# A change to a kernel

A Trainium2 kernel in raw Bass for eight cores. Each change is traced through the code before it is run; then its result is given, and at the end why.

## The inputs

From the reference program:

~~~python
D_MODEL = 2048
BATCH = 4
SEQ = 2048
DEPTH = 1
DEC_BATCH = 128
DEC_SEQ = 4
PAST_LEN = 8192
HEAD_DIM = 64
ATTN_WIDTH = D_MODEL // 2
N_HEADS = ATTN_WIDTH // HEAD_DIM
N_KV_HEADS = max(1, N_HEADS // 8)
GROUP = N_HEADS // N_KV_HEADS
WINDOW = 128
BLOCK = 128
GMLP_WIDTH = D_MODEL - ATTN_WIDTH
GMLP_HEADS = 8
GMLP_HEAD_DIM = GMLP_WIDTH // GMLP_HEADS
CHUNK = 128
D_FF = 4 * D_MODEL
NUM_BUCKETS = 32
MAX_DISTANCE = 128
EPS = 1e-6
Q_COLS = N_HEADS * HEAD_DIM
KV_COLS = N_KV_HEADS * HEAD_DIM
IN_COLS = Q_COLS + 2 * KV_COLS + 2 * GMLP_WIDTH
SPLITS = (Q_COLS, Q_COLS + KV_COLS, Q_COLS + 2 * KV_COLS, Q_COLS + 2 * KV_COLS + GMLP_WIDTH)
def setup_inputs(seed: int = 0) -> dict:
    key = jax.random.key(seed)
    ks = jax.random.split(key, 24)
    f32 = jnp.float32
    def nrm(k, shape, scale):
        return jax.random.normal(k, shape, f32) * scale
    cw = min(WINDOW, PAST_LEN)
    d_s = D_MODEL ** -0.5
    return {
        'x_prompt': nrm(ks[0], (BATCH, SEQ, D_MODEL), 1.0),
        'x_sample': nrm(ks[1], (DEC_BATCH, DEC_SEQ, D_MODEL), 1.0),
        'cache_k': nrm(ks[2], (DEPTH, DEC_BATCH, cw, N_KV_HEADS, HEAD_DIM), 1.0),
        'cache_v': nrm(ks[3], (DEPTH, DEC_BATCH, cw, N_KV_HEADS, HEAD_DIM), 1.0),
        'c_prompt': nrm(ks[4], (BATCH, D_MODEL), 1.0),
        'c_sample': nrm(ks[5], (DEC_BATCH, D_MODEL), 1.0),
        'rel_bias_table': nrm(ks[6], (NUM_BUCKETS, N_HEADS), 0.5),
        'w_ada': nrm(ks[7], (DEPTH, D_MODEL, 6 * D_MODEL), 0.5 * d_s),
        'b_ada': nrm(ks[8], (DEPTH, 6 * D_MODEL), 0.02),
        'g_pre_mix': 1.0 + nrm(ks[9], (DEPTH, D_MODEL), 0.05),
        'w_in': nrm(ks[10], (DEPTH, D_MODEL, IN_COLS), d_s),
        'attn_sinks': nrm(ks[11], (DEPTH, N_HEADS), 1.0),
        'gmlp_v_gain': 1.0 + nrm(ks[12], (DEPTH, GMLP_HEADS, GMLP_HEAD_DIM), 0.05),
        'gmlp_w_s': nrm(ks[13], (DEPTH, GMLP_HEADS, CHUNK, CHUNK), CHUNK ** -0.5),
        'gmlp_b_s': 1.0 + nrm(ks[14], (DEPTH, GMLP_HEADS, CHUNK), 0.05),
        'g_attn_out': 1.0 + nrm(ks[15], (DEPTH, ATTN_WIDTH), 0.05),
        'g_gmlp_out': 1.0 + nrm(ks[16], (DEPTH, GMLP_WIDTH), 0.05),
        'w_out': nrm(ks[17], (DEPTH, D_MODEL, D_MODEL), d_s),
        'g_post_mix': 1.0 + nrm(ks[18], (DEPTH, D_MODEL), 0.05),
        'g_pre_ff': 1.0 + nrm(ks[19], (DEPTH, D_MODEL), 0.05),
        'w_ff1': nrm(ks[20], (DEPTH, D_MODEL, D_FF), d_s),
        'w_ff2': nrm(ks[21], (DEPTH, D_FF, D_MODEL), D_FF ** -0.5),
        'g_post_ff': 1.0 + nrm(ks[22], (DEPTH, D_MODEL), 0.05),
    }
~~~

## The kernel

This version passes the check below. Parts that the changes do not touch are left out, as marked.

~~~python
import math
import numpy as np
import concourse.bass as bass
import concourse.mybir as mybir
from concourse.bass_utils import run_bass_kernel_spmd
F32 = mybir.dt.float32
BF16 = mybir.dt.bfloat16
AF = mybir.ActivationFunctionType
ALU = mybir.AluOpType
AX = mybir.AxisListType
NCORES = 8
D = 2048
TP, TS, TH = 1024, 64, 128
TM = TP + TS
TT = TM + TH
GROUPS = [(0, 512), (512, 512), (1024, 64)]
EPS = 1e-6
NEG = -30000.0
UNITW = 4096
SBUF_BASE = 16512
def build_program():
    nc = bass.Bass("TRN2", target_bir_lowering=False)
    def din(name, shape):
        return nc.dram_tensor(name, list(shape), F32, kind="ExternalInput").ap()
    def dout(name, shape):
        return nc.dram_tensor(name, list(shape), F32, kind="ExternalOutput").ap()
# ... lines 27 to 48 left out
    wff1_d = din("wff1_u", [32, 128, UNITW])
    wff2_d = din("wff2_u", [32, 128, UNITW])
    yT = dout("yT", [D, TM])
# ... lines 52 to 54 left out
    a_dr_t = nc.dram_tensor("a_scr", [16, 383], F32)
    a_dr = a_dr_t.ap()
    x1_dr = nc.dram_tensor("x1_scr", [D, TM], F32).ap()
    def sem(name):
        return nc.alloc_semaphore(name)
    def sb(name, off, shape, dt=F32):
        n = 1
        for s in shape:
            n *= s
        t = nc.alloc_sbuf_tensor_at(name, [128, n], dt, offset=SBUF_BASE + 4 * off).ap()
        if len(shape) == 2:
            t = t.rearrange("p (a b) -> p a b", a=shape[0])
        elif len(shape) == 3:
            t = t.rearrange("p (a b c) -> p a b c", a=shape[0], b=shape[1])
        return t
    ident_f = sb("ident_f", 0, [128])
    ident_b = sb("ident_b", 128, [128], BF16)
    ones_b = sb("ones_b", 192, [128], BF16)
# ... lines 73 to 80 left out
    cf = sb("cf", 2880, [16, 17])
# ... lines 82 to 85 left out
    ring = [sb("ring%d" % i, 3600 + 2048 * i, [UNITW], BF16) for i in range(4)]
    HT = sb("HT", 11792, [16, TT], BF16)
    RBC = sb("RBC", 21520, [TT])
    XT = sb("XT", 22736, [16, TT])
# ... lines 90 to 118 left out
    QT = sb("QT", 29736, [8, TM], BF16)
    KT = sb("KT", 34088, [TT], BF16)
    GUT = sb("GUT", 34696, [8, TM], BF16)
    KOUT = sb("KOUT", 39048, [192])
    GV = sb("GV", 39240, [9, 1024], BF16)
    V = sb("V", 43848, [10, 128], BF16)
# ... lines 125 to 127 left out
    GVOUT = sb("GVOUT", 44488, [1024])
    VOUT = sb("VOUT", 45512, [2, 128])
# ... lines 130 to 133 left out
    MT = sb("MT", 11792, [16, TM], BF16)
    RA = sb("RA", 21520, [TM])
# ... lines 136 to 138 left out
    SQA = [sb("SQA%d" % i, 49096 + 128 * i, [256], BF16) for i in range(2)]
    st2 = [sb("st2_%d" % i, 49352 + 16 * i, [16]) for i in range(3)]
    Vn = sb("Vn", 44488, [16, 128], BF16)
    QS = sb("QS", 45512, [16, 32], BF16)
    SS2 = [sb("SS2_%d" % i, 45768 + 528 * i, [4, 132]) for i in range(2)]
    Ps = [sb("Ps%d" % i, 46824 + 264 * i, [4, 132], BF16) for i in range(2)]
    PTS = sb("PTS", 47352, [4, 32], BF16)
    PTN = sb("PTN", 47416, [4, 32], BF16)
    sst = [sb("sst%d" % i, 47480 + 32 * i, [32]) for i in range(2)]
    SQS = sb("SQS", 47544, [512], BF16)
    GO = [sb("GO%d" % i, 44488 + 512 * i, [4, 128]) for i in range(2)]
    SQG = [sb("SQG%d" % i, 45512 + 256 * i, [4, 128], BF16) for i in range(3)]
    RG = sb("RG", 46288, [TM])
    OT = sb("OT", 22736, [16, TM])
# ... lines 153 to 163 left out
    H2T = sb("H2T", 11792, [16, TM], BF16)
    W2G = [sb("W2G%d" % i, o, [2, 2048], BF16) for i, o in enumerate((7696, 9744, 20496, 49872))]
    W2H = [sb("W2H%d" % i, 11792 + 2048 * i, [2, 2048], BF16) for i in range(4)]
    ACC = sb("ACC", 22736, [16, TM])
    HID = sb("HID", 40144, [16, TM], BF16)
    rl = [sb("rl%d" % i, 48848 + 512 * i, [512]) for i in range(2)]
    sqf = [sb("sqf%d" % i, 40144 + 544 * i, [TM], BF16) for i in range(2)]
    RB4 = sb("RB4", 41232, [TM])
    yo = [sb("yo%d" % i, 42320 + 1088 * i, [TM]) for i in range(3)]
    xf = [sb("xf%d" % i, 45584 + 1088 * i, [TM]) for i in range(3)]
    ftm = [sb("ftm%d" % i, 48848 + 1088 * i, [TM]) for i in range(2)]
    fts = sb("fts", 51024, [64])
    ps = [nc.alloc_psum_tensor("ps%d" % i, [128, 512], F32).ap() for i in range(8)]
    ada_order = [u for i in range(8) for u in (i, 8 + i)] + list(range(16, 48))
    U_WI, U_ADA2, U_WO, U_W1 = 16, 30, 62, 70
    def slot_of(U):
        return U % 4 if U < U_W1 else (U - U_W1) % 2
    def loads_of(U):
        return U // 4 + 1 if U < U_W1 else 18 + (U - U_W1) // 2 + 1
# ... lines 183 to 185 left out
    ld_ring = [sem("ld_ring%d" % i) for i in range(4)]
# ... lines 187 to 198 left out
    st_k, st_v, st_gv, st_y = sem("st_k"), sem("st_v"), sem("st_gv"), sem("st_y")
# ... lines 200 to 209 left out
    wo_mm, wo_a, wo_b, wo_o, wo_sq, wo_ss, wo_rb = (sem("wo_mm"), sem("wo_a"), sem("wo_b"), sem("wo_o"), sem("wo_sq"),
                                                    sem("wo_ss"), sem("wo_rb"))
    rb2_a, rb3_v, rb3_a = sem("rb2_a"), sem("rb3_v"), sem("rb3_a")
    ld_xc, rs_d, x1_sq, x1_ss, st_x1 = [sem("ld_xc%d" % i) for i in range(3)], sem("rs_d"), sem("x1_sq"), sem("x1_ss"), sem("st_x1")
    md_x, md_s, md_d, md_a = sem("md_x"), sem("md_s"), sem("md_d"), sem("md_a")
    ld_w2 = [sem("ld_w2_%d" % i) for i in range(4)]
    f1_mm, f1_a, f1_v, f2_mm, f2_a, f2_v = sem("f1_mm"), sem("f1_a"), sem("f1_v"), sem("f2_mm"), sem("f2_a"), sem("f2_v")
    ff_sq, ff_ss, rb4_v, rb4_a = sem("ff_sq"), sem("ff_ss"), sem("rb4_v"), sem("rb4_a")
    ld_xf, fr_d = [sem("ld_xf%d" % i) for i in range(3)], sem("fr_d")
    st_yo = [sem("st_yo%d" % i) for i in range(3)]
    SSG = [(0, 512), (512, 512), (1024, 192)]
    FM = [("q", c) for c in range(8)] + [("k", 0)] + [("gu", h) for h in range(8)]
    FMG = [(ci, kind, idx, o, n) for ci, (kind, idx) in enumerate(FM)
           for (o, n) in GROUPS + ([(TM, TH)] if kind == "k" else [])]
    NFM = len(FMG)
    TILES = [(t_ * 128, 128) for t_ in range(8)] + [(TP, TS)]
    VTILES = TILES + [(TM, TH)]
    G_KOUT = [g for g, f in enumerate(FMG) if f[1] == "k" and f[3] in (512, 1024)]
    G_GV, G_V = NFM, NFM + 36
    NIN = G_V + 10
    G_VOUT = [G_V + 7, G_V + 8]
    ATT = [(qb, m) for qb in range(8) for m in range(4)]
    def seg(s):
        return modT[:, s * 16:(s + 1) * 16, :]
    def gbc(i):
        return gT[:, i * 16:(i + 1) * 16].unsqueeze(2).broadcast_to([128, 16, 17])
    def bt(ap):
        return ap.rearrange("p (b t) -> p b t", t=4)
    def pair(ap):
        return ap.rearrange("p (a b) -> p a b", a=2)
    def att_dv(idx):
        return 2 * idx + min(idx, 4)
    def sp(e):
# ... lines 243 to 247 left out
        for kc in range(16):
# ... lines 249 to 253 left out
        for b_ in range(16):
            e.dma_start(out=mrep[b_ * 4:(b_ + 1) * 4, :, :], in_=wsT_d[0:4, :, 0:4]).then_inc(ld_mrep, 16)
        e.dma_start(out=bsr[0:1], in_=bs_d.rearrange("o (h i) -> o h i", h=8)).then_inc(ld_bs, 16)
        e.dma_start(out=vgain, in_=vgain_d.partition_broadcast(128)).then_inc(ld_vg, 16)
# ... lines 258 to 285 left out
        for b_ in range(16):
            e.dma_start(out=Vn[0:4, b_, :], in_=V[b_ * 4:(b_ + 1) * 4, 8, :]).then_inc(ld_vn, 16)
        for kc in range(16):
            if kc == 0:
# ... lines 290 to 293 left out
        e.wait_ge(f2_mm, 384)
        for kc in range(16):
            if kc >= 3:
                e.wait_ge(fr_d, 4 * (kc - 3) + 4)
            if kc == 0:
                e.wait_ge(st_x1, 256)
            e.dma_start(out=xf[kc % 3], in_=x1_dr[kc * 128:(kc + 1) * 128, :]).then_inc(ld_xf[kc % 3], 16)
# ... lines 301 to 303 left out
        for i in range(3):
            e.wait_ge(st_yo[i], 16 * len(range(i, 16, 3)))
    def last_group(u):
        return max(g for g, f in enumerate(FMG) if f[0] // 2 == u)
    def pool(e):
        def ring_load(U, src):
            e.dma_start(out=ring[slot_of(U)], in_=src, max_dma_last_dim=4096).then_inc(ld_ring[slot_of(U)], 16)
        def ada_load(n):
            if n >= 48:
                return
            if 4 <= n < 16 or n >= 20:
                e.wait_ge(ada_mm, n - 3)
            elif n >= 16:
                e.wait_ge(in_mm, (G_GV + 18, G_GV + 27, G_V, NIN)[n - 16])
            ring_load(n if n < 16 else U_ADA2 + n - 16, wada_d[ada_order[n]])
        def wi_load(n):
            if n >= 14:
                return
            if n < 4:
                e.wait_ge(ada_mm, 13 + n)
            elif n < 13:
                e.wait_ge(in_mm, last_group(n - 4) + 1)
            else:
                e.wait_ge(in_mm, G_GV + 9)
            ring_load(U_WI + n, wfm_d[n] if n < 9 else wtm_d[n - 9])
        def wo_load(n):
            if n >= 8:
                return
            if n < 4:
                e.wait_ge(ada_mm, 45 + n)
            else:
                e.wait_ge(wo_mm, 12 * (n - 3))
            ring_load(U_WO + n, wout_d[n])
        def w1_load(u):
            if u < 2:
                e.wait_ge(wo_mm, 84 + 12 * u)
            else:
                e.wait_ge(f1_mm, 6 * (u - 1))
            ring_load(U_W1 + u, wff1_d[u])
        def w2_load(g):
            if g == 0:
                e.wait_ge(md_d, 16)
                e.wait_ge(md_a, 16)
            elif g < 7:
                e.wait_ge(f2_mm, 48 * g)
            else:
                e.wait_ge(f1_mm, 192)
            for uu in range(4):
                dst = W2G[uu] if g < 7 else W2H[uu]
                e.dma_start(out=dst.rearrange("p a b -> p (a b)"), in_=wff2_d[g * 4 + uu],
                            max_dma_last_dim=4096).then_inc(ld_w2[uu], 16)
# ... lines 355 to 361 left out
        e.wait_ge(mod_a, 16)
        e.dma_start(out=KcT.rearrange("p a b -> p (a b)"), in_=ckT_d, max_dma_last_dim=4096).then_inc(ld_kc, 16)
        e.dma_start(out=Vc.rearrange("p a b -> p (a b)"), in_=cv_d, max_dma_last_dim=4096).then_inc(ld_vc, 16)
        for n in range(3, 12):
            wi_load(n)
# ... lines 367 to 375 left out
        for t in range(35):
            idx = t - 2
            if 0 <= idx < 32:
# ... lines 379 to 382 left out
                e.wait_ge(att_x, idx + 1)
                e.tensor_tensor(stb[:, 12:16], stb[:, 4:8], stb[:, 8:12], ALU.add).then_inc(att_p, 1)
                e.wait_ge(att_p, 4 * idx + 2)
                e.tensor_tensor(stb[:, 12:16], stb[:, 12:16], mone, ALU.pow).then_inc(att_p, 1)
# ... lines 387 to 396 left out
        for it in range(48):
            m, (o, n) = it // 3, GROUPS[it % 3]
            if it % 6 == 0:
                wo_load(it // 6 + 3)
            e.wait_ge(wo_b, it + 1)
            e.tensor_tensor(OT[:, m, o:o + n], ta[it % 2][:, 0:n], tb[it % 2][:, 0:n], ALU.add).then_inc(wo_o, 1)
        for u in range(4):
            w1_load(u)
        nw1 = 4
        for g in range(8):
            w2_load(g)
            while nw1 < min(10 + 4 * g, 32):
                w1_load(nw1)
                nw1 += 1
    def dve(e):
        def ada_evict(n, bank):
            u = ada_order[n]
            e.wait_ge(ada_mm, n + 1)
            e.tensor_tensor(modT[:, 2 * u:2 * u + 2, :], pair(ps[bank][:, 0:34]),
                            badaT[:, 2 * u:2 * u + 2].unsqueeze(2).broadcast_to([128, 2, 17]), ALU.add).then_inc(ada_ev, 1)
            if n in (23, 39, 47):
                e.wait_ge(ada_ev, n + 1)
            if n == 23:
                e.tensor_tensor(cm, seg(2), gbc(1), ALU.mult).then_inc(cst2, 1)
            if n == 39:
                e.scalar_tensor_tensor(a2, seg(4), 1.0, gbc(2), ALU.add, ALU.mult).then_inc(cst2, 1)
            if n == 47:
                e.tensor_tensor(cf, seg(5), gbc(3), ALU.mult).then_inc(cst2, 1)
        e.wait_ge(ld_c, 80)
        e.tensor_copy(ident_b, ident_f).then_inc(cst_v, 1)
        e.memset(ones_b, 1.0).then_inc(cst_v, 1)
        e.wait_ge(ssx_mm, 16)
        for gi, (o, n) in enumerate(SSG):
# ... lines 430 to 600 left out
        def rg_scale(ti):
            o, n = TILES[ti]
            e.wait_ge(gm_ss, 2 * ti + 2)
            e.tensor_scalar(RG[:, o:o + n], ps[6][:, 0:n], 1.0 / 1024, EPS, ALU.mult, ALU.add).then_inc(gm_rg, 1)
        for ti, (o, n) in enumerate(TILES):
# ... lines 606 to 624 left out
        for it in range(48):
# ... lines 626 to 633 left out
        for gi, (o, n) in enumerate(GROUPS):
# ... lines 635 to 637 left out
        for kc in range(16):
# ... lines 639 to 652 left out
        for gi, (o, n) in enumerate(GROUPS):
# ... lines 654 to 656 left out
        for kc in range(16):
# ... lines 658 to 668 left out
            e.tensor_tensor(bt(H2T[:, kc, TP:TM]), bt(tmpsb),
                            modT[:, 48 + kc, 1:17].unsqueeze(2).broadcast_to([128, 16, 4]), ALU.add).then_inc(md_d, 1)
        def ffn1_square(g):
            for G in range(24 * g, 24 * g + 24):
                hs, (o, n) = (G // 3) % 16, GROUPS[G % 3]
                e.wait_ge(f1_a, G + 1)
                if g >= 2:
                    e.wait_ge(f2_mm, 48 * (g - 1))
                e.tensor_tensor(HID[:, hs, o:o + n], rl[G % 2][:, 0:n], rl[G % 2][:, 0:n], ALU.mult).then_inc(f1_v, 1)
        ffn1_square(0)
        for g in range(8):
            if g < 7:
                ffn1_square(g + 1)
            if g >= 1:
                for G in range(48 * g, 48 * g + 48):
                    m, (o, n) = (G // 3) % 16, GROUPS[G % 3]
                    e.wait_ge(f2_mm, G + 1)
                    if g == 1:
                        e.wait_ge(f2_a, G - 48 + 1)
                    else:
                        e.wait_ge(f2_v, G - 96 + 1)
                    e.tensor_tensor(ACC[:, m, o:o + n], ps[f2_bank(G)][:, 0:n], ACC[:, m, o:o + n], ALU.add).then_inc(f2_v, 1)
        e.wait_ge(ff_ss, 16)
        for gi, (o, n) in enumerate(GROUPS):
            e.tensor_scalar(RB4[:, o:o + n], ps[gi][:, 0:n], 1.0 / D, EPS, ALU.mult, ALU.add).then_inc(rb4_v, 1)
        e.wait_ge(rb4_a, 2)
        e.wait_ge(cst2, 3)
        e.wait_ge(f2_v, 336)
        for kc in range(16):
            x_, t_, y_ = xf[kc % 3], ftm[kc % 2], yo[kc % 3]
            k = 4 * kc
            if kc >= 1:
                e.wait_ge(fr_d, k)
            e.tensor_tensor(t_, ACC[:, kc, :], RB4, ALU.mult).then_inc(fr_d, 1)
            e.wait_ge(fr_d, k + 1)
            e.wait_ge(ld_xf[kc % 3], 16 * (kc // 3 + 1))
            if kc >= 3:
                e.wait_ge(st_yo[kc % 3], 16 * (kc // 3))
            e.scalar_tensor_tensor(y_[:, 0:TP], t_[:, 0:TP], cf[:, kc, 0:1], x_[:, 0:TP], ALU.mult, ALU.add).then_inc(fr_d, 1)
            e.tensor_tensor(bt(fts), bt(t_[:, TP:TM]), cf[:, kc, 1:17].unsqueeze(2).broadcast_to([128, 16, 4]),
                            ALU.mult).then_inc(fr_d, 1)
            e.wait_ge(fr_d, k + 3)
            e.tensor_tensor(y_[:, TP:TM], fts, x_[:, TP:TM], ALU.add).then_inc(fr_d, 1)
    def act(e):
        def rsqrt(ap, done, at=0):
            e.activation(ap, ap, AF.Ln).then_inc(done, 1)
            e.wait_ge(done, at + 1)
            e.activation(ap, ap, AF.Exp, scale=-0.5).then_inc(done, 1)
        e.wait_ge(ld_cT, 16)
        e.activation(siluT, cT, AF.Silu).then_inc(silu_ok, 1)
        for kc in range(16):
            e.wait_ge(ld_x[kc], 16)
            if kc >= 2:
                e.wait_ge(ssx_mm, kc - 1)
            e.activation(sqx[kc % 2], XT[:, kc, :], AF.Square).then_inc(sq_x, 1)
        e.wait_ge(rbc_v, 3)
        rsqrt(RBC, rbc_a)
        for kc in range(16):
# ... lines 727 to 741 left out
        for it in range(36):
# ... lines 743 to 752 left out
        for ti, (o, n) in enumerate(VTILES):
# ... lines 754 to 784 left out
        def samp_exp(grp):
            S, P, st = SS2[grp % 2], Ps[grp % 2], sst[grp % 2]
            e.wait_ge(sm_d, 8 * grp + 4)
            if grp >= 2:
                e.wait_ge(sm_t, grp - 1)
            for l in range(4):
                i = e.activation(P[0:32, l, :], S[0:32, l, :], AF.Exp, bias=st[0:32, l:l + 1],
                                 accum_out=st[0:32, 4 + l:5 + l])
            i.then_inc(sm_a, 1)
            e.wait_ge(sm_d, 8 * grp + 5)
            e.activation(st[0:32, 8:12], st[0:32, 8:12], AF.Exp).then_inc(sm_a, 1)
# ... lines 796 to 808 left out
        for it in range(18):
# ... lines 810 to 816 left out
        for it in range(48):
# ... lines 818 to 824 left out
        for kc in range(16):
            e.wait_ge(rs_d, 4 * kc + 4)
            if kc >= 2:
                e.wait_ge(x1_ss, kc - 1)
            e.activation(sq1[kc % 2], OT[:, kc, :], AF.Square).then_inc(x1_sq, 1)
            e.dma_start(out=x1_dr[kc * 128:(kc + 1) * 128, :], in_=OT[:, kc, :]).then_inc(st_x1, 16)
        e.wait_ge(rb3_v, 3)
        rsqrt(RB3, rb3_a)
        for kc in range(16):
            e.wait_ge(md_x, kc + 1)
            e.activation(H2T[:, kc, 0:TP], tmpb[kc % 2][:, 0:TP], AF.Identity, bias=modT[:, 48 + kc, 0:1],
                         scale=a2[:, kc, 0:1]).then_inc(md_a, 1)
        def ffn1_relu(g):
            for G in range(24 * g, 24 * g + 24):
                n = GROUPS[G % 3][1]
                e.wait_ge(f1_mm, G + 1)
                if G >= 2:
                    e.wait_ge(f1_v, G - 1)
                e.activation(rl[G % 2][:, 0:n], ps[f1_bank(G)][:, 0:n], AF.Relu).then_inc(f1_a, 1)
        e.wait_ge(md_d, 16)
        e.wait_ge(md_a, 16)
        ffn1_relu(0)
        for g in range(8):
            if g < 7:
                ffn1_relu(g + 1)
            if g == 0:
                e.wait_ge(st_x1, 256)
                for G in range(48):
                    m, (o, n) = G // 3, GROUPS[G % 3]
                    e.wait_ge(f2_mm, G + 1)
                    e.activation(ACC[:, m, o:o + n], ps[f2_bank(G)][:, 0:n], AF.Identity).then_inc(f2_a, 1)
        e.wait_ge(f2_mm, 384)
        for m in range(16):
            e.wait_ge(f2_v, 288 + 3 * (m + 1))
            if m >= 2:
                e.wait_ge(ff_ss, m - 1)
            e.activation(sqf[m % 2], ACC[:, m, :], AF.Square).then_inc(ff_sq, 1)
        e.wait_ge(rb4_v, 3)
        rsqrt(RB4, rb4_a)
        for kc in range(16):
            e.wait_ge(fr_d, 4 * kc + 4)
            e.dma_start(out=yT[kc * 128:(kc + 1) * 128, :], in_=yo[kc % 3]).then_inc(st_yo[kc % 3], 16)
    def f1_seq(G):
        g = G // 24
        return G if g == 0 else 24 + (g - 1) * 72 + G % 24
    def f2_seq(G):
        g = G // 48
        return 24 + g * 72 + (24 if g < 7 else 0) + G % 48
    def f1_bank(G):
        return f1_seq(G) % 8
    def f2_bank(G):
        return f2_seq(G) % 8
    FFN_SEQ = {f1_seq(G): (1, G) for G in range(192)} | {f2_seq(G): (2, G) for G in range(384)}
    def pe(e):
        def ada_unit(n, bank):
            U = n if n < 16 else U_ADA2 + n - 16
            w = ring[slot_of(U)].rearrange("p (k j c) -> p k j c", k=16, j=2)
            e.wait_ge(ld_ring[slot_of(U)], 16 * loads_of(U))
            if 2 <= n < 16:
                e.wait_ge(ada_ev, n - 1)
            elif n >= 16:
                e.wait_ge(ada_ev, n)
            for j in range(2):
                for kc in range(16):
                    i = e.matmul(ps[bank][:, j * 17:(j + 1) * 17], w[:, kc, j, :], siluT[:, kc, :], start=kc == 0, stop=kc == 15)
            i.then_inc(ada_mm, 1)
        e.wait_ge(cst_v, 2)
        for kc in range(16):
# ... lines 893 to 901 left out
        def in_bank(g):
            if g == 0:
                e.wait_ge(rbc_v, 3)
            if g == 3:
                e.wait_ge(tab_v, 4)
            if g == 6:
                e.wait_ge(ada_ev, 16)
            if g >= 8:
                e.wait_ge(in_ev, g - 7)
            if g - 8 in G_KOUT:
                e.wait_ge(kout_v, G_KOUT.index(g - 8) + 1)
            return ps[g % 8]
        e.wait_ge(mod_d, 16)
        e.wait_ge(mod_a, 16)
        for g, (ci, kind, idx, o, n) in enumerate(FMG):
            U = U_WI + ci // 2
# ... lines 918 to 923 left out
        for u in range(5):
            U = U_WI + 9 + u
# ... lines 926 to 949 left out
        def att_transpose(idx):
            ptb = ps[4].bitcast(BF16)
            e.wait_ge(att_p, 4 * idx + 4)
            if idx >= 1:
                e.wait_ge(att_cp, idx)
            for s in range(4):
                for kb in range(2):
                    i = e.transpose(ptb[:, (2 * s + kb) * 128:(2 * s + kb + 1) * 128], Pb[idx % 3][:, s, kb * 128:(kb + 1) * 128], ident_b)
            i.then_inc(att_tr, 1)
# ... lines 959 to 971 left out
        def att_sumsq(idx):
            qb, m = ATT[idx]
            e.wait_ge(att_o, idx + 1)
            if m == 0 and qb >= 1:
                e.wait_ge(att_ra, qb)
            for j in range(2):
                i = e.matmul(ps[6][:, 0:128], ones_b, SQA[idx % 2][:, j * 128:(j + 1) * 128], start=m == 0 and j == 0,
                             stop=m == 3 and j == 1)
            i.then_inc(att_fin, 1)
# ... lines 981 to 995 left out
        def samp_qk(grp):
            if grp >= 2:
                e.wait_ge(sm_d, 8 * (grp - 2) + 2)
            for l in range(4):
                b_, kvh = 2 * grp + l // 2, l % 2
                hp, base = slice(kvh * 64, kvh * 64 + 64), (l // 2) * 256
                bank, lh = ps[(grp % 2) * 2 + kvh], QS[kvh * 64:kvh * 64 + 64, b_, :]
                e.matmul(bank[0:32, base:base + 128], lh, KcT[hp, b_, :], start=True, stop=True)
                i = e.matmul(bank[0:32, base + 128:base + 132], lh, KT[hp, TP + b_ * 4:TP + b_ * 4 + 4], start=True, stop=True)
                if l >= 2:
                    i.then_inc(sm_s, 1)
# ... lines 1007 to 1038 left out
        def gm_sumsq(it):
            ti, hh = it // 2, it % 2
            n = TILES[ti][1]
            e.wait_ge(gm_sq, it + 1)
            if hh == 0:
                if ti == 0:
                    e.wait_ge(smo_ra, 1)
                else:
                    e.wait_ge(gm_rg, ti)
            for h4 in range(4):
                i = e.matmul(ps[6][:, 0:n], ones_b, SQG[it % 3][:, h4, 0:n], start=hh == 0 and h4 == 0, stop=hh == 1 and h4 == 3)
            i.then_inc(gm_ss, 1)
        e.wait_ge(gv_o, 36)
        e.wait_ge(ws_v, 8)
        for ti, (o, n) in enumerate(TILES):
# ... lines 1054 to 1074 left out
        def wo_sumsq(it):
            m, gi, n = it // 3, it % 3, GROUPS[it % 3][1]
            e.wait_ge(wo_sq, it + 1)
            e.matmul(ps[5 + gi][:, 0:n], ones_b, sqo[it % 3][:, 0:n], start=m == 0, stop=m == 15).then_inc(wo_ss, 1)
# ... lines 1079 to 1081 left out
        for it in range(48):
            m, (o, n) = it // 3, GROUPS[it % 3]
            U = U_WO + m // 2
            w = ring[slot_of(U)].rearrange("p (k j c) -> p k j c", k=16, j=2)
            e.wait_ge(ld_ring[slot_of(U)], 16 * loads_of(U))
            for h in range(2):
                k = 2 * it + h
                if k >= 5:
                    if h == 0:
                        e.wait_ge(wo_b, (k - 6) // 2 + 1)
                    else:
                        e.wait_ge(wo_a, (k - 5) // 2 + 1)
                for kc in range(8 * h, 8 * h + 8):
                    i = e.matmul(ps[k % 5][:, 0:n], w[:, kc, m % 2, :], MT[:, kc, o:o + n], start=kc == 8 * h, stop=kc == 8 * h + 7)
                i.then_inc(wo_mm, 1)
            if it >= 2:
                wo_sumsq(it - 2)
        wo_sumsq(46)
        wo_sumsq(47)
        e.wait_ge(wo_b, 48)
        for kc in range(16):
            e.wait_ge(x1_sq, kc + 1)
# ... lines 1104 to 1106 left out
        def ffn_bank(s):
            if s >= 8:
                k, G = FFN_SEQ[s - 8]
                if k == 1:
                    e.wait_ge(f1_a, G + 1)
                elif G < 48:
                    e.wait_ge(f2_a, G + 1)
                else:
                    e.wait_ge(f2_v, G - 48 + 1)
            return ps[s % 8]
        def ffn1(g):
            for G in range(24 * g, 24 * g + 24):
                j, (o, n) = G // 3, GROUPS[G % 3]
                U = U_W1 + j // 2
                w = ring[slot_of(U)].rearrange("p (k j c) -> p k j c", k=16, j=2)
                e.wait_ge(ld_ring[slot_of(U)], 16 * loads_of(U))
                pt = ffn_bank(f1_seq(G))
                for kc in range(16):
                    i = e.matmul(pt[:, 0:n], w[:, kc, j % 2, :], H2T[:, kc, o:o + n], start=kc == 0, stop=kc == 15)
                i.then_inc(f1_mm, 1)
        def ffn2(g):
            e.wait_ge(f1_v, 24 * (g + 1))
            W = W2G if g < 7 else W2H
            for G in range(48 * g, 48 * g + 48):
                m, (o, n) = (G // 3) % 16, GROUPS[G % 3]
                pt = ffn_bank(f2_seq(G))
                for k8 in range(8):
                    if G == 48 * g and k8 % 2 == 0:
                        e.wait_ge(ld_w2[k8 // 2], 16 * (g + 1))
                    i = e.matmul(pt[:, 0:n], W[k8 // 2][:, k8 % 2, m * 128:(m + 1) * 128], HID[:, (g * 8 + k8) % 16, o:o + n],
                                 start=k8 == 0, stop=k8 == 7)
                i.then_inc(f2_mm, 1)
# ... lines 1139 to 1141 left out
        for g in range(8):
            if g < 7:
                ffn1(g + 1)
            ffn2(g)
        e.wait_ge(f2_v, 336)
        for m in range(16):
            e.wait_ge(ff_sq, m + 1)
            for gi, (o, n) in enumerate(GROUPS):
                i = e.matmul(ps[gi][:, 0:n], ones_b, sqf[m % 2][:, o:o + n], start=m == 0, stop=m == 15)
            i.then_inc(ff_ss, 1)
# ... lines 1152 to 1158 left out
def _t5_bucket_np(n):
    n = np.maximum(n, 0)
    nf = np.maximum(n, 1).astype(np.float32)
    large = 16 + (np.log(nf / np.float32(16)) / np.float32(math.log(8.0)) * np.float32(16)).astype(np.int32)
    large = np.minimum(large, 31)
    return np.where(n < 16, n, large)
def _units_kjc(w, nu):
    return np.ascontiguousarray(w.reshape(16, 128, nu, 2, 128).transpose(2, 1, 0, 3, 4).reshape(nu, 128, UNITW))
_PROGRAM = {}
def kernel(x_prompt, x_sample, cache_k, cache_v, c_prompt, c_sample, rel_bias_table, w_ada, b_ada,
# ... lines 1169 to 1191 left out
    for kc in range(16):
# ... lines 1193 to 1200 left out
    wff2_u = np.ascontiguousarray(np.asarray(w_ff2, f32)[0].reshape(32, 2, 128, 2048).transpose(0, 2, 1, 3).reshape(32, 128, UNITW))
    def fm16(g):
        return np.asarray(g, f32).reshape(16, 128).T
# ... lines 1204 to 1268 left out
~~~

## The check

Each version is built for the chip and then run in the instruction-level simulator with its race detector on. The run must end, and the outputs must be finite and agree with the reference within bounds. A version can fail by a data race, a semaphore race, a deadlock, NaN or inf, wrong values, a read of memory that it has not written, or a refusal by the build. The simulator fills memory that was never written with NaN and refuses most reads of bytes that still belong to an earlier tile.

## Change 1, to the kernel above

~~~diff
--- before.py
+++ after.py
@@ -162,24 +162,24 @@
     tmpb = [sb("tmpb%d" % i, 48912 + 1088 * i, [TM]) for i in range(2)]
     tmpsb = sb("tmpsb", 51088, [64])
     H2T = sb("H2T", 11792, [16, TM], BF16)
-    W2G = [sb("W2G%d" % i, o, [2, 2048], BF16) for i, o in enumerate((7696, 9744, 20496, 49872))]
-    W2H = [sb("W2H%d" % i, 11792 + 2048 * i, [2, 2048], BF16) for i in range(4)]
+    FSLOT = [7696, 9744, 3600, 5648, 20496, 49872]
+    fring = [sb("fring%d" % i, o, [UNITW], BF16) for i, o in enumerate(FSLOT)]
     ACC = sb("ACC", 22736, [16, TM])
     HID = sb("HID", 40144, [16, TM], BF16)
     rl = [sb("rl%d" % i, 48848 + 512 * i, [512]) for i in range(2)]
-    sqf = [sb("sqf%d" % i, 40144 + 544 * i, [TM], BF16) for i in range(2)]
-    RB4 = sb("RB4", 41232, [TM])
-    yo = [sb("yo%d" % i, 42320 + 1088 * i, [TM]) for i in range(3)]
-    xf = [sb("xf%d" % i, 45584 + 1088 * i, [TM]) for i in range(3)]
-    ftm = [sb("ftm%d" % i, 48848 + 1088 * i, [TM]) for i in range(2)]
-    fts = sb("fts", 51024, [64])
+    x1a = sb("x1a", 11792, [8, TM])
+    x1b = sb("x1b", 40144, [4, TM])
+    x1c = sb("x1c", 48848, [4, TM])
+    x1t = [x1a[:, i, :] for i in range(8)] + [x1b[:, i, :] for i in range(4)] + [x1c[:, i, :] for i in range(4)]
+    sqf = [sb("sqf%d" % i, 20496 + 256 * i, [512], BF16) for i in range(3)]
+    RB4 = sb("RB4", 21264, [TM])
     ps = [nc.alloc_psum_tensor("ps%d" % i, [128, 512], F32).ap() for i in range(8)]
     ada_order = [u for i in range(8) for u in (i, 8 + i)] + list(range(16, 48))
-    U_WI, U_ADA2, U_WO, U_W1 = 16, 30, 62, 70
+    U_WI, U_ADA2, U_WO = 16, 30, 62
     def slot_of(U):
-        return U % 4 if U < U_W1 else (U - U_W1) % 2
+        return U % 4
     def loads_of(U):
-        return U // 4 + 1 if U < U_W1 else 18 + (U - U_W1) // 2 + 1
+        return U // 4 + 1
     ld_c = sem("ld_c")
     ld_x = [sem("ld_x%d" % i) for i in range(16)]
     ld_cT = sem("ld_cT")
@@ -212,11 +212,11 @@
     rb2_a, rb3_v, rb3_a = sem("rb2_a"), sem("rb3_v"), sem("rb3_a")
     ld_xc, rs_d, x1_sq, x1_ss, st_x1 = [sem("ld_xc%d" % i) for i in range(3)], sem("rs_d"), sem("x1_sq"), sem("x1_ss"), sem("st_x1")
     md_x, md_s, md_d, md_a = sem("md_x"), sem("md_s"), sem("md_d"), sem("md_a")
-    ld_w2 = [sem("ld_w2_%d" % i) for i in range(4)]
+    ld_f = [sem("ld_f%d" % i) for i in range(6)]
     f1_mm, f1_a, f1_v, f2_mm, f2_a, f2_v = sem("f1_mm"), sem("f1_a"), sem("f1_v"), sem("f2_mm"), sem("f2_a"), sem("f2_v")
     ff_sq, ff_ss, rb4_v, rb4_a = sem("ff_sq"), sem("ff_ss"), sem("rb4_v"), sem("rb4_a")
-    ld_xf, fr_d = [sem("ld_xf%d" % i) for i in range(3)], sem("fr_d")
-    st_yo = [sem("st_yo%d" % i) for i in range(3)]
+    ld_res, fr_u, fr_s, fr_v, fr_p = sem("ld_res"), sem("fr_u"), sem("fr_s"), sem("fr_v"), sem("fr_p")
+    fr_f, fr_c, fr_cp = sem("fr_f"), sem("fr_c"), sem("fr_cp")
     SSG = [(0, 512), (512, 512), (1024, 192)]
     FM = [("q", c) for c in range(8)] + [("k", 0)] + [("gu", h) for h in range(8)]
     FMG = [(ci, kind, idx, o, n) for ci, (kind, idx) in enumerate(FM)
@@ -229,6 +229,35 @@
     NIN = G_V + 10
     G_VOUT = [G_V + 7, G_V + 8]
     ATT = [(qb, m) for qb in range(8) for m in range(4)]
+    TAIL = [(0, 512), (512, 384), (896, 192)]
+    CBLK = [(0, 8), (8, 12), (12, 16)]
+    LAG = 4
+    FSEQ = [(1, G) for G in range(24)]
+    for g_ in range(8):
+        if g_ < 7:
+            FSEQ += [(1, G) for G in range(24 * (g_ + 1), 24 * (g_ + 2))]
+        FSEQ += [(2, G) for G in range(48 * g_, 48 * (g_ + 1))]
+    FBANK, FPREV, last_in = {}, {}, {}
+    for s_, key in enumerate(FSEQ):
+        b_ = s_ % 8 if key < (2, 336) else (key[1] - 336) % 6
+        FBANK[key], FPREV[key] = b_, last_in.get(b_)
+        last_in[b_] = key
+        if key == (2, 335):
+            SS_PREV = [last_in[6], last_in[7]]
+    F_W1, F_W2, FUNITS = {}, {}, []
+    for g_ in range(-1, 8):
+        if g_ < 7:
+            for u_ in range(4 * (g_ + 1), 4 * (g_ + 2)):
+                F_W1[u_] = len(FUNITS)
+                FUNITS.append((1, u_))
+        if g_ >= 0:
+            for u_ in range(4 * g_, 4 * (g_ + 1)):
+                F_W2[u_] = len(FUNITS)
+                FUNITS.append((2, u_))
+    def f2_job(G):
+        if G < 336:
+            return (G // 3) % 16, GROUPS[G % 3]
+        return (G - 336) % 16, TAIL[(G - 336) // 16]
     def seg(s):
         return modT[:, s * 16:(s + 1) * 16, :]
     def gbc(i):
@@ -239,6 +268,16 @@
         return ap.rearrange("p (a b) -> p a b", a=2)
     def att_dv(idx):
         return 2 * idx + min(idx, 4)
+    def c_add(e, m0, m1, x1, x0, done, at):
+        o = TAIL[2][0]
+        k = m1 - m0
+        pr, sa = ACC[:, m0:m1, o:TP], ACC[:, m0:m1, TP:TM]
+        e.tensor_tensor(pr, pr, RB4[:, o:TP].unsqueeze(1).broadcast_to([128, k, TP - o]), ALU.mult).then_inc(done, 1)
+        e.tensor_tensor(sa, sa, RB4[:, TP:TM].unsqueeze(1).broadcast_to([128, k, TS]), ALU.mult).then_inc(done, 1)
+        e.wait_ge(done, at + 1)
+        e.tensor_tensor(pr, pr, x1[:, x0:x0 + k, o:TP], ALU.add).then_inc(done, 1)
+        e.wait_ge(done, at + 2)
+        e.tensor_tensor(sa, sa, x1[:, x0:x0 + k, TP:TM], ALU.add).then_inc(done, 1)
     def sp(e):
         e.dma_start(out=ident_f, in_=ident_d).then_inc(ld_c, 16)
         e.dma_start(out=gT, in_=gT_d).then_inc(ld_c, 16)
@@ -291,18 +330,37 @@
             if kc >= 3:
                 e.wait_ge(rs_d, 4 * (kc - 3) + 4)
             e.dma_start(out=xc[kc % 3], in_=xT[kc * 128:(kc + 1) * 128, 0:TM]).then_inc(ld_xc[kc % 3], 16)
-        e.wait_ge(f2_mm, 384)
-        for kc in range(16):
-            if kc >= 3:
-                e.wait_ge(fr_d, 4 * (kc - 3) + 4)
-            if kc == 0:
-                e.wait_ge(st_x1, 256)
-            e.dma_start(out=xf[kc % 3], in_=x1_dr[kc * 128:(kc + 1) * 128, :]).then_inc(ld_xf[kc % 3], 16)
+        e.wait_ge(st_x1, 256)
+        e.wait_ge(f1_mm, 192)
+        for kc in range(8):
+            e.dma_start(out=x1t[kc], in_=x1_dr[kc * 128:(kc + 1) * 128, :]).then_inc(ld_res, 16)
+        e.wait_ge(f2_mm, 336)
+        e.wait_ge(f1_v, 192)
+        for kc in range(8, 16):
+            e.dma_start(out=x1t[kc], in_=x1_dr[kc * 128:(kc + 1) * 128, :]).then_inc(ld_res, 16)
+        for ti in range(2):
+            o, n = TAIL[ti]
+            for m in range(16):
+                if ti == 0:
+                    e.wait_ge(fr_p, m + 1)
+                elif m % 2 == 0:
+                    e.wait_ge(fr_p, 16 + m // 2 + 1)
+                else:
+                    e.wait_ge(fr_v, m // 2 + 1)
+                e.dma_start(out=yT[m * 128:(m + 1) * 128, o:o + n], in_=ACC[:, m, o:o + n]).then_inc(st_y, 16)
+        o, n = TAIL[2]
+        for blk, (m0, m1) in enumerate(CBLK):
+            if blk < 2:
+                e.wait_ge(fr_c, 4 * blk + 4)
+            else:
+                e.wait_ge(fr_cp, 4)
+            for m in range(m0, m1, 4):
+                e.dma_start(out=yT[m * 128:(m + 4) * 128, o:o + n].rearrange("(a p) t -> p a t", p=128),
+                            in_=ACC[:, m:m + 4, o:o + n]).then_inc(st_y, 16)
         e.wait_ge(st_k, 16)
         e.wait_ge(st_v, 32)
         e.wait_ge(st_gv, 16)
-        for i in range(3):
-            e.wait_ge(st_yo[i], 16 * len(range(i, 16, 3)))
+        e.wait_ge(st_y, 36 * 16)
     def last_group(u):
         return max(g for g, f in enumerate(FMG) if f[0] // 2 == u)
     def pool(e):
@@ -334,24 +392,22 @@
             else:
                 e.wait_ge(wo_mm, 12 * (n - 3))
             ring_load(U_WO + n, wout_d[n])
-        def w1_load(u):
-            if u < 2:
-                e.wait_ge(wo_mm, 84 + 12 * u)
-            else:
-                e.wait_ge(f1_mm, 6 * (u - 1))
-            ring_load(U_W1 + u, wff1_d[u])
-        def w2_load(g):
-            if g == 0:
+        def ffn_load(f):
+            if f < 4:
+                e.wait_ge(wo_mm, 60 + 12 * f)
+            elif f == 4:
+                e.wait_ge(wo_b, 48)
+            elif f == 5:
                 e.wait_ge(md_d, 16)
                 e.wait_ge(md_a, 16)
-            elif g < 7:
-                e.wait_ge(f2_mm, 48 * g)
             else:
-                e.wait_ge(f1_mm, 192)
-            for uu in range(4):
-                dst = W2G[uu] if g < 7 else W2H[uu]
-                e.dma_start(out=dst.rearrange("p a b -> p (a b)"), in_=wff2_d[g * 4 + uu],
-                            max_dma_last_dim=4096).then_inc(ld_w2[uu], 16)
+                k, u = FUNITS[f - 6]
+                if k == 1:
+                    e.wait_ge(f1_mm, 6 * (u + 1))
+                else:
+                    e.wait_ge(f2_mm, 12 * (u + 1))
+            k, u = FUNITS[f]
+            e.dma_start(out=fring[f % 6], in_=wff1_d[u] if k == 1 else wff2_d[u], max_dma_last_dim=4096).then_inc(ld_f[f % 6], 16)
         e.memset(mhalf, -0.5).then_inc(cst_g, 1)
         e.memset(mone, -1.0).then_inc(cst_g, 1)
         for n in range(16):
@@ -400,14 +456,19 @@
                 wo_load(it // 6 + 3)
             e.wait_ge(wo_b, it + 1)
             e.tensor_tensor(OT[:, m, o:o + n], ta[it % 2][:, 0:n], tb[it % 2][:, 0:n], ALU.add).then_inc(wo_o, 1)
-        for u in range(4):
-            w1_load(u)
-        nw1 = 4
-        for g in range(8):
-            w2_load(g)
-            while nw1 < min(10 + 4 * g, 32):
-                w1_load(nw1)
-                nw1 += 1
+        for f in range(64):
+            ffn_load(f)
+        for ti in range(2):
+            o, n = TAIL[ti]
+            for m in range(0, 16, ti + 1):
+                e.wait_ge(fr_u, 16 * ti + m + 1)
+                e.wait_ge(ld_res, 256)
+                e.tensor_tensor(ACC[:, m, o:o + n], ACC[:, m, o:o + n], x1t[m][:, o:o + n], ALU.add).then_inc(fr_p, 1)
+        m0, m1 = CBLK[2]
+        e.wait_ge(rb4_a, 6)
+        e.wait_ge(fr_f, 16)
+        e.wait_ge(fr_s, 1)
+        c_add(e, m0, m1, x1c, 0, fr_cp, 0)
     def dve(e):
         def ada_evict(n, bank):
             u = ada_order[n]
@@ -675,40 +736,56 @@
                 if g >= 2:
                     e.wait_ge(f2_mm, 48 * (g - 1))
                 e.tensor_tensor(HID[:, hs, o:o + n], rl[G % 2][:, 0:n], rl[G % 2][:, 0:n], ALU.mult).then_inc(f1_v, 1)
+        def ffn2_add(G):
+            m, (o, n) = f2_job(G)
+            e.wait_ge(f2_mm, G + 1)
+            if G < 96:
+                e.wait_ge(f2_a, G - 48 + 1)
+            elif G < 336:
+                e.wait_ge(f2_v, G - 96 + 1)
+            elif G % 16 == 0:
+                e.wait_ge(f2_v, 288)
+            e.tensor_tensor(ACC[:, m, o:o + n], ps[FBANK[(2, G)]][:, 0:n], ACC[:, m, o:o + n], ALU.add).then_inc(f2_v, 1)
         ffn1_square(0)
         for g in range(8):
             if g < 7:
                 ffn1_square(g + 1)
-            if g >= 1:
+            if 1 <= g < 7:
                 for G in range(48 * g, 48 * g + 48):
-                    m, (o, n) = (G // 3) % 16, GROUPS[G % 3]
-                    e.wait_ge(f2_mm, G + 1)
-                    if g == 1:
-                        e.wait_ge(f2_a, G - 48 + 1)
-                    else:
-                        e.wait_ge(f2_v, G - 96 + 1)
-                    e.tensor_tensor(ACC[:, m, o:o + n], ps[f2_bank(G)][:, 0:n], ACC[:, m, o:o + n], ALU.add).then_inc(f2_v, 1)
-        e.wait_ge(ff_ss, 16)
-        for gi, (o, n) in enumerate(GROUPS):
-            e.tensor_scalar(RB4[:, o:o + n], ps[gi][:, 0:n], 1.0 / D, EPS, ALU.mult, ALU.add).then_inc(rb4_v, 1)
-        e.wait_ge(rb4_a, 2)
+                    ffn2_add(G)
+        def rb4_scale(ti):
+            o, n = TAIL[ti]
+            e.wait_ge(ff_ss, 16 * (ti + 1))
+            e.tensor_scalar(RB4[:, o:o + n], ps[6 + ti % 2][:, 0:n], 1.0 / D, EPS, ALU.mult, ALU.add).then_inc(rb4_v, 1)
+        def y_scale(ti, m):
+            o, n = TAIL[ti]
+            e.wait_ge(rb4_a, 2 * ti + 2)
+            e.scalar_tensor_tensor(ACC[:, m, o:o + n], ACC[:, m, o:o + n], cf[:, m, 0:1], RB4[:, o:o + n], ALU.mult,
+                                   ALU.mult).then_inc(fr_u, 1)
+            if ti == 1 and m % 2 == 1:
+                e.wait_ge(fr_u, 16 * ti + m + 1)
+                e.wait_ge(ld_res, 256)
+                e.tensor_tensor(ACC[:, m, o:o + n], ACC[:, m, o:o + n], x1t[m][:, o:o + n], ALU.add).then_inc(fr_v, 1)
         e.wait_ge(cst2, 3)
-        e.wait_ge(f2_v, 336)
-        for kc in range(16):
-            x_, t_, y_ = xf[kc % 3], ftm[kc % 2], yo[kc % 3]
-            k = 4 * kc
-            if kc >= 1:
-                e.wait_ge(fr_d, k)
-            e.tensor_tensor(t_, ACC[:, kc, :], RB4, ALU.mult).then_inc(fr_d, 1)
-            e.wait_ge(fr_d, k + 1)
-            e.wait_ge(ld_xf[kc % 3], 16 * (kc // 3 + 1))
-            if kc >= 3:
-                e.wait_ge(st_yo[kc % 3], 16 * (kc // 3))
-            e.scalar_tensor_tensor(y_[:, 0:TP], t_[:, 0:TP], cf[:, kc, 0:1], x_[:, 0:TP], ALU.mult, ALU.add).then_inc(fr_d, 1)
-            e.tensor_tensor(bt(fts), bt(t_[:, TP:TM]), cf[:, kc, 1:17].unsqueeze(2).broadcast_to([128, 16, 4]),
-                            ALU.mult).then_inc(fr_d, 1)
-            e.wait_ge(fr_d, k + 3)
-            e.tensor_tensor(y_[:, TP:TM], fts, x_[:, TP:TM], ALU.add).then_inc(fr_d, 1)
+        for ti in range(3):
+            for m in range(16):
+                ffn2_add(336 + 16 * ti + m)
+                if ti >= 1 and m == 2:
+                    rb4_scale(ti - 1)
+                if ti >= 1 and m >= LAG:
+                    y_scale(ti - 1, m - LAG)
+            if ti >= 1:
+                for m in range(16 - LAG, 16):
+                    y_scale(ti - 1, m)
+        e.wait_ge(ff_sq, 48)
+        sa = ACC[:, :, TP:TM].rearrange("p m (b t) -> p m b t", t=4)
+        e.tensor_tensor(sa, sa, cf[:, :, 1:17].unsqueeze(3).broadcast_to([128, 16, 16, 4]), ALU.mult).then_inc(fr_s, 1)
+        rb4_scale(2)
+        e.wait_ge(fr_s, 1)
+        e.wait_ge(fr_f, 16)
+        e.wait_ge(rb4_a, 6)
+        c_add(e, 0, 8, x1a, 0, fr_c, 0)
+        c_add(e, 8, 12, x1b, 0, fr_c, 4)
     def act(e):
         def rsqrt(ap, done, at=0):
             e.activation(ap, ap, AF.Ln).then_inc(done, 1)
@@ -840,7 +917,7 @@
                 e.wait_ge(f1_mm, G + 1)
                 if G >= 2:
                     e.wait_ge(f1_v, G - 1)
-                e.activation(rl[G % 2][:, 0:n], ps[f1_bank(G)][:, 0:n], AF.Relu).then_inc(f1_a, 1)
+                e.activation(rl[G % 2][:, 0:n], ps[FBANK[(1, G)]][:, 0:n], AF.Relu).then_inc(f1_a, 1)
         e.wait_ge(md_d, 16)
         e.wait_ge(md_a, 16)
         ffn1_relu(0)
@@ -852,29 +929,20 @@
                 for G in range(48):
                     m, (o, n) = G // 3, GROUPS[G % 3]
                     e.wait_ge(f2_mm, G + 1)
-                    e.activation(ACC[:, m, o:o + n], ps[f2_bank(G)][:, 0:n], AF.Identity).then_inc(f2_a, 1)
-        e.wait_ge(f2_mm, 384)
-        for m in range(16):
-            e.wait_ge(f2_v, 288 + 3 * (m + 1))
-            if m >= 2:
-                e.wait_ge(ff_ss, m - 1)
-            e.activation(sqf[m % 2], ACC[:, m, :], AF.Square).then_inc(ff_sq, 1)
-        e.wait_ge(rb4_v, 3)
-        rsqrt(RB4, rb4_a)
-        for kc in range(16):
-            e.wait_ge(fr_d, 4 * kc + 4)
-            e.dma_start(out=yT[kc * 128:(kc + 1) * 128, :], in_=yo[kc % 3]).then_inc(st_yo[kc % 3], 16)
-    def f1_seq(G):
-        g = G // 24
-        return G if g == 0 else 24 + (g - 1) * 72 + G % 24
-    def f2_seq(G):
-        g = G // 48
-        return 24 + g * 72 + (24 if g < 7 else 0) + G % 48
-    def f1_bank(G):
-        return f1_seq(G) % 8
-    def f2_bank(G):
-        return f2_seq(G) % 8
-    FFN_SEQ = {f1_seq(G): (1, G) for G in range(192)} | {f2_seq(G): (2, G) for G in range(384)}
+                    e.activation(ACC[:, m, o:o + n], ps[FBANK[(2, G)]][:, 0:n], AF.Identity).then_inc(f2_a, 1)
+        for ti in range(3):
+            o, n = TAIL[ti]
+            for m in range(16):
+                it = 16 * ti + m
+                e.wait_ge(f2_v, 288 + it + 1)
+                if it >= 3:
+                    e.wait_ge(ff_ss, it - 2)
+                e.activation(sqf[it % 3][:, 0:n], ACC[:, m, o:o + n], AF.Square).then_inc(ff_sq, 1)
+                if ti == 2:
+                    e.wait_ge(ff_sq, it + 1)
+                    e.activation(ACC[:, m, o:TP], ACC[:, m, o:TP], AF.Identity, scale=cf[:, m, 0:1]).then_inc(fr_f, 1)
+            e.wait_ge(rb4_v, ti + 1)
+            rsqrt(RB4[:, o:o + n], rb4_a, 2 * ti)
     def pe(e):
         def ada_unit(n, bank):
             U = n if n < 16 else U_ADA2 + n - 16
@@ -1104,51 +1172,60 @@
             for gi, (o, n) in enumerate(GROUPS):
                 i = e.matmul(ps[gi][:, 0:n], ones_b, sq1[kc % 2][:, o:o + n], start=kc == 0, stop=kc == 15)
             i.then_inc(x1_ss, 1)
-        def ffn_bank(s):
-            if s >= 8:
-                k, G = FFN_SEQ[s - 8]
-                if k == 1:
-                    e.wait_ge(f1_a, G + 1)
-                elif G < 48:
-                    e.wait_ge(f2_a, G + 1)
-                else:
-                    e.wait_ge(f2_v, G - 48 + 1)
-            return ps[s % 8]
+        def bank_read(key):
+            k, G = key
+            if k == 1:
+                e.wait_ge(f1_a, G + 1)
+            elif G < 48:
+                e.wait_ge(f2_a, G + 1)
+            else:
+                e.wait_ge(f2_v, G - 48 + 1)
         def ffn1(g):
             for G in range(24 * g, 24 * g + 24):
                 j, (o, n) = G // 3, GROUPS[G % 3]
-                U = U_W1 + j // 2
-                w = ring[slot_of(U)].rearrange("p (k j c) -> p k j c", k=16, j=2)
-                e.wait_ge(ld_ring[slot_of(U)], 16 * loads_of(U))
-                pt = ffn_bank(f1_seq(G))
+                f = F_W1[j // 2]
+                w = fring[f % 6].rearrange("p (k j c) -> p k j c", k=16, j=2)
+                if G % 6 == 0:
+                    e.wait_ge(ld_f[f % 6], 16 * (f // 6 + 1))
+                if FPREV[(1, G)]:
+                    bank_read(FPREV[(1, G)])
                 for kc in range(16):
-                    i = e.matmul(pt[:, 0:n], w[:, kc, j % 2, :], H2T[:, kc, o:o + n], start=kc == 0, stop=kc == 15)
+                    i = e.matmul(ps[FBANK[(1, G)]][:, 0:n], w[:, kc, j % 2, :], H2T[:, kc, o:o + n], start=kc == 0, stop=kc == 15)
                 i.then_inc(f1_mm, 1)
-        def ffn2(g):
-            e.wait_ge(f1_v, 24 * (g + 1))
-            W = W2G if g < 7 else W2H
-            for G in range(48 * g, 48 * g + 48):
-                m, (o, n) = (G // 3) % 16, GROUPS[G % 3]
-                pt = ffn_bank(f2_seq(G))
-                for k8 in range(8):
-                    if G == 48 * g and k8 % 2 == 0:
-                        e.wait_ge(ld_w2[k8 // 2], 16 * (g + 1))
-                    i = e.matmul(pt[:, 0:n], W[k8 // 2][:, k8 % 2, m * 128:(m + 1) * 128], HID[:, (g * 8 + k8) % 16, o:o + n],
-                                 start=k8 == 0, stop=k8 == 7)
-                i.then_inc(f2_mm, 1)
+        def ffn2_group(G, g):
+            m, (o, n) = f2_job(G)
+            f = F_W2[4 * g + m // 4]
+            w = fring[f % 6].rearrange("p (k c) -> p k c", k=8)
+            if m % 4 == 0:
+                e.wait_ge(ld_f[f % 6], 16 * (f // 6 + 1))
+            bank_read(FPREV[(2, G)])
+            for k8 in range(8):
+                i = e.matmul(ps[FBANK[(2, G)]][:, 0:n], w[:, k8, (m % 4) * 128:(m % 4 + 1) * 128],
+                             HID[:, (g * 8 + k8) % 16, o:o + n], start=k8 == 0, stop=k8 == 7)
+            i.then_inc(f2_mm, 1)
+        def ff_sumsq(it):
+            ti, m = it // 16, it % 16
+            n = TAIL[ti][1]
+            e.wait_ge(ff_sq, it + 1)
+            if m == 0:
+                if ti < 2:
+                    bank_read(SS_PREV[ti])
+                else:
+                    e.wait_ge(rb4_v, 1)
+            e.matmul(ps[6 + ti % 2][:, 0:n], ones_b, sqf[it % 3][:, 0:n], start=m == 0, stop=m == 15).then_inc(ff_ss, 1)
         e.wait_ge(md_d, 16)
         e.wait_ge(md_a, 16)
         ffn1(0)
         for g in range(8):
             if g < 7:
                 ffn1(g + 1)
-            ffn2(g)
-        e.wait_ge(f2_v, 336)
-        for m in range(16):
-            e.wait_ge(ff_sq, m + 1)
-            for gi, (o, n) in enumerate(GROUPS):
-                i = e.matmul(ps[gi][:, 0:n], ones_b, sqf[m % 2][:, o:o + n], start=m == 0, stop=m == 15)
-            i.then_inc(ff_ss, 1)
+            e.wait_ge(f1_v, 24 * (g + 1))
+            for G in range(48 * g, 48 * g + 48):
+                ffn2_group(G, g)
+                if G >= 338:
+                    ff_sumsq(G - 338)
+        ff_sumsq(46)
+        ff_sumsq(47)
     with nc.Block() as block:
         block.tensor(pe)
         block.scalar(act)
@@ -1198,7 +1275,7 @@
     perm = np.array(perm)
     wout_u = _units_kjc(np.asarray(w_out, f32)[0][perm, :], 8)
     wff1_u = _units_kjc(np.asarray(w_ff1, f32)[0], 32)
-    wff2_u = np.ascontiguousarray(np.asarray(w_ff2, f32)[0].reshape(32, 2, 128, 2048).transpose(0, 2, 1, 3).reshape(32, 128, UNITW))
+    wff2_u = np.ascontiguousarray(np.asarray(w_ff2, f32)[0].reshape(8, 8, 128, 4, 512).transpose(0, 3, 2, 1, 4).reshape(32, 128, UNITW))
     def fm16(g):
         return np.asarray(g, f32).reshape(16, 128).T
     gT = np.ascontiguousarray(np.concatenate([fm16(g_pre_mix[0]), fm16(g_post_mix[0]), fm16(g_pre_ff[0]), fm16(g_post_ff[0])], axis=1))
~~~

### Trace

1. Hunks in order.
 - Layout: `fring[0..5]` at 7696, 9744, 3600, 5648, 20496, 49872 replaces W2G/W2H and the W1 use of `ring`. `x1a/x1b/x1c`, three `sqf` and `RB4` get new places. xf/yo/ftm/fts go.
 - Semaphores: `ld_f[6]`, `ld_res`, `fr_u/s/v/p/f/c/cp` arrive. `ld_w2`, `ld_xf`, `fr_d`, `st_yo` go.
 - Tables: TAIL, CBLK, FSEQ, FBANK, FPREV, FUNITS, `f2_job`, and a `c_add` helper.
 - SP: 16 residual loads and 36 output stores.
 - Pool: `ffn_load` for 64 units, residual adds, one `c_add`.
 - DVE: `ffn2_add`, `rb4_scale`, `y_scale`, sample scaling, two `c_add`.
 - ACT: per-tile Square and rsqrt, plus a scale for the last tile.
 - PE: `fring` operands, sumsq interleaved in g=7.
 - Host: new wff2 order.

2. Space, in bytes. `x1c` spans words 48848 to 53200, so its end is 16512 + 4·53200 = 229312. A partition has 224 KiB = 229376. It fits, ending 64 bytes below that. `fring5` ends at word 51920, below that.

3. Aliases. ACC is 22736–40144 and HID is 40144–48848 (544 words per slot). `rl` is 48848–49872. `x1a` is 11792–20496, exactly H2T. `x1b` is 40144–44496, exactly HID slots 0–7. `x1c` covers `rl` and `fring5`. `sqf` (20496–21264) and RB4 (21264–22352) lie in `fring4` (20496–22544).

4. Can residual loads strike live data? `x1a` loads follow `e.wait_ge(f1_mm, 192)`, after every matmul that reads H2T. `x1b` and `x1c` follow `f2_mm` 336 and `f1_v` 192. HID slots for g=6 are (48+k8)%16 = 0–7, finished at 336; g=7 uses 8–15, above 44496. `rl` is last read by the square that makes f1_v 192. The x1 contents in DRAM are complete by `st_x1` 256. These overlays hold.

5. Weight ring order. FUNITS: f0–3 are w1 0–3, f4–7 w1 4–7, f8–11 w2 0–3, then alternating fours; f56–59 are w2 24–27 and f60–63 are w2 28–31. PE consumes in that order.
 - f=6 waits FUNITS[0]: f1_mm 6, which is the six groups of unit 0.
 - f=14 waits FUNITS[8]: f2_mm 12, four m times three groups.
 - f=63 waits FUNITS[57], w2 25: f2_mm 312, which is m 4–7 of g=6 (G 300–311).
 - PE waits `16 * (f // 6 + 1)`; f=60 on slot 0 gives 176, eleven loads.
 One load per slot is in flight, because the next waits for consumption, so no count mixes.

6. First loads against the output projection. wo unit n=4 has U=66, slot 2, at word 7696, which is `fring[0]`. Its last matmul makes wo_mm 60, matching `60 + 12 * f`; n=5,6,7 give 72, 84, 96 for 9744, 3600, 5648. f=5 overlaps `tmpb[1]` and waits md_d and md_a. f=4 now waits only `wo_b` 48 where md_d was awaited before. RA (21520) is inside it, and RA is presumably consumed by the evictions. The projection's temporaries and the eviction lines are left out, so what else may live in 20496–21520 after wo_b 48 is not decidable from the print. The same holds for 7696–11792 loaded earlier than before.

7. wff2 layout. `reshape(8, 8, 128, 4, 512).transpose(0, 3, 2, 1, 4)` makes unit 4g+mc hold p, k8, c. PE picks `F_W2[4 * g + m // 4]`, views `(k c)` with k=8, and slices (m%4)·128. For g=0, m=5: unit 1, columns 128–255 of its 512, being model columns 640–767. Right.

8. Banks. `(2, 336)` has s=528; before it s%8 continues the old rotation. Entries 520–527 are G 328–335 on banks 0–7, so FPREV[(2,336)] is (2,328), and SS_PREV is [(2,334), (2,335)] on banks 6 and 7. From 336 banks are 0–5: G=342 waits for f2_v 289, the add of 336. Sumsq tile 0 on bank 6 waits f2_v 287; tile 1 on bank 7 waits 288. Tile 2 returns to bank 6 after `rb4_v` 1, the read of tile 0. No two engines meet in a bank.

9. Does the interleave deadlock? PE does G=353, then sumsq(15), then G=354, then sumsq(16), which needs ff_sq 17. ACT stops after square 15 on rb4_v 1. DVE reaches `rb4_scale(0)` after add 354 (m==2), needing f2_mm 355 and ff_ss 16: both issued before sumsq(16). Then rb4_v 1 frees ACT, which does rsqrt and square 16, and PE moves. At tile 2 the same shape: sumsq(31) at G=369, add 370, `rb4_scale(1)`, then sumsq(32). At the end sumsq(46), (47) follow G=383. It runs through.

10. sqf reuse: it≥3 waits ff_ss it−2, the reader of it−3. The first sqf write follows f2_v 289, hence G=336 and all earlier matmuls; the last fring4 unit f=58 (w2 26) is in g=6. Closed by PE finishing matmuls in program order.

11. ACC ordering in tail. Tail columns do not match GROUPS, so add 336 must follow all adds to 335: `elif G % 16 == 0: e.wait_ge(f2_v, 288)`. `y_scale` overwrites ACC after `rb4_a` 2ti+2, which lies behind all that tile's squares through ff_ss and rb4_v. Its result is awaited: Pool uses fr_u 16·ti+m+1; DVE's odd m waits fr_u and `ld_res` 256. SP's waits: fr_p m+1 for tile 0, fr_p 16+m/2+1 for even m, fr_v m//2+1 for odd. Last even m=14: fr_p 24, exactly 16+8.

12. Last tile. ACT squares, waits ff_sq, scales 896–1023 in place (fr_f to 16). cf is safe, since f2_v 337 comes after DVE's `cst2` wait. DVE scales samples 1024–1087 after ff_sq 48; those bytes are disjoint from ACT's. The cf broadcast has three free dimensions, as the three 3-D patterns of that instruction permit by the Trainium skill's page on DVE scalar operands. `c_add` waits rb4_a 6, fr_f 16, fr_s 1; at=0 waits 1 and 2, at=4 waits 5 and 6, and SP waits 4 and 8. Pool uses its own fr_cp and m 12–15 with x1c; no PSUM operand reaches Pool.

13. Could y stores be miscounted? 32 stores plus two, one and one four-chunk stores give 36, matching `36 * 16`. st_y has no printed earlier increment. Removed names (W2G, xf, U_W1, f1_bank) have no printed remaining use.

14. Weighing: every printed chain closes. The riskiest new access is the f=4 load into 20496–22544 after only `e.wait_ge(wo_b, 48)`; the RA use and the temporaries are unseen. If it fails, a data race there would come first. The forecast is a pass.

Verdict before the run: it passes the check (chance of passing: 77 in 100).

### Result

The version passed the check. It also gave the right result on a Trainium2 chip.

## Why change 1 passed

A near version read memory that it had not written, or went out of bounds:

~~~text
RuntimeError: Attempt to read data for sbuf tensor x1a_195 (id: 158) accessed memory that's potentially conflicting with
  - x1t0_179 (line 64, 
~~~

From that version to this one:

~~~diff
--- before.py
+++ after.py
@@ -168,10 +168,8 @@
     HID = sb("HID", 40144, [16, TM], BF16)
     rl = [sb("rl%d" % i, 48848 + 512 * i, [512]) for i in range(2)]
-    x1t = ([sb("x1t%d" % i, 11792 + 1088 * i, [TM]) for i in range(8)]
-           + [sb("x1t%d" % (8 + i), 40144 + 1088 * i, [TM]) for i in range(4)]
-           + [sb("x1t%d" % (12 + i), 48848 + 1088 * i, [TM]) for i in range(4)])
     x1a = sb("x1a", 11792, [8, TM])
     x1b = sb("x1b", 40144, [4, TM])
     x1c = sb("x1c", 48848, [4, TM])
+    x1t = [x1a[:, i, :] for i in range(8)] + [x1b[:, i, :] for i in range(4)] + [x1c[:, i, :] for i in range(4)]
     sqf = [sb("sqf%d" % i, 20496 + 256 * i, [512], BF16) for i in range(3)]
     RB4 = sb("RB4", 21264, [TM])
~~~

The near version broke at the residual. SP loads it chunk by chunk through `x1t[kc]`, while `c_add` reads it in blocks as `x1[:, x0:x0 + k, o:TP]` with `x1a`, `x1b` or `x1c`. The line that keeps this right is `x1t = [x1a[:, i, :] for i in range(8)] + ...`: writer and reader use one allocation, and `e.wait_ge(ld_res, 256)` stands behind all sixteen loads.

In the near version each `x1t%d` was its own `sb(...)` allocation; the first eight, at `11792 + 1088 * i`, lay over the same bytes as `x1a`. The DMA into `x1t0` made those bytes its own, and a read through `x1a` was refused. The message names the pair, `x1a_195` and `x1t0_179`; the reading instruction is not printed, but in the printed code only the `c_add` call with `x1a` reads through that allocation.

The deciding rule is the checker's, shown by the message and the stated check: in most reads, SBUF bytes must be read under the allocation that wrote them. Addresses and waits are equal in both versions, so the near version would likely compute correctly on a chip (not run). This version passed on one.

The trace in hindsight. The forecast was right. Steps 4, 8, 9 and 11 carry it, closing the overlays, banks, interleave and tail adds. The trace never asked under which name `c_add` reads the residual, the near version's fault; step 4 closes only when the loads may land, and leaves `x1c` over `fring5` open (its last unit, f=59, belongs to g=6, done by f2_mm 336).

Step 12 is false: "f2_v 337 comes after DVE's `cst2` wait". f2_v ends at 336 (G 48 to 383); ACT's first scale follows f2_v 321, and adds from 289 on follow that wait. The conclusion stands.

Step 6 says that RA is inside `fring[4]`; RA starts there but ends at word 22608, past 22544, so the two only overlap. Step 6 rests on left-out lines, step 13 on `st_y` having no unseen increment; the pass shows no fault from either.

To carry over. When a change reads several separately loaded SBUF chunks as one block, check that the loads and the block reads go through views of a single allocation, because this simulator refuses most reads through another allocation at the same address even when every wait is right.
